# A change to a kernel

A Trainium2 kernel in Tile. Each change is traced through the code before it is run; then its result is given, and at the end why.

## The inputs

From the reference program:

~~~python
D_MODEL = 1024
BATCH = 1
SEQ = 512
DEPTH = 2
GRID_W = 64
CTX_LEN = 256
GDN_HEADS = 4
GDN_DK = 128
GDN_DV = 128
GDN_QK = GDN_HEADS * GDN_DK
GDN_V = GDN_HEADS * GDN_DV
GDN_CHUNK = 64
GDN_SHORT_CONV = 5
POOL_WINDOWS = (2, 4, 8, 16)
N_POOL = len(POOL_WINDOWS)
POOL_DIM = D_MODEL // 2
POOL_GROUP = POOL_DIM // N_POOL
E_K = GDN_QK
E_V = 2 * GDN_QK
E_GATE = E_V + GDN_V
E_POOL = E_GATE + GDN_V
E_SCAL = E_POOL + POOL_DIM
EVEN_IN = E_SCAL + 4 * GDN_HEADS
EVEN_MIX = GDN_V + POOL_DIM
SC_DIM = D_MODEL // 2
SC_WIDTH = 3
CF_DIM = D_MODEL // 2
CF_WIDTH = 31
ODD_IN = 3 * SC_DIM + 2 * CF_DIM
ODD_MIX = SC_DIM + CF_DIM
D_FF = ((8 * D_MODEL // 3 + 127) // 128) * 128
FFN_CONV = 3
ALPHA = (2 * DEPTH) ** 0.25
BETA = (8 * DEPTH) ** -0.25
LN_EPS = 1e-5
RMS_EPS = 1e-6
kernel_name = 'hybrid_gdn_pool_conv_diffusion_block'
_first_inputs = setup_inputs
_narrow_inputs = setup_inputs
~~~

The reference program's inputs, by name, type and shape:

~~~text
x: float32 [1, 512, 1024]
c: float32 [1, 1024]
ctx: float32 [1, 256, 1024]
c_ctx: float32 [1024]
ada_w: float32 [2, 1024, 6144]
ada_b: float32 [2, 6144]
ln_g: float32 [2, 2, 1024]
ln_b: float32 [2, 2, 1024]
even_w_in: float32 [1024, 2576]
even_w_out: float32 [1024, 1024]
gdn_conv_w: float32 [5, 1536]
gdn_a_log: float32 [2, 4]
gdn_dt_bias: float32 [2, 4]
gdn_norm_w: float32 [128]
pool_w: float32 [4, 128, 128]
pool_scale: float32 [512]
odd_w_in: float32 [1024, 2560]
odd_w_out: float32 [1024, 1024]
sconv_w: float32 [3, 512]
conf_conv_w: float32 [31, 512]
conf_ln_g: float32 [512]
conf_ln_b: float32 [512]
ffn_w_up: float32 [2, 1024, 5632]
ffn_conv_w: float32 [2, 3, 3, 2816]
ffn_w_down: float32 [2, 2816, 1024]
~~~

## The kernel

This version passes the check below. Parts that the changes do not touch are left out, as marked.

~~~python
import math
from contextlib import ExitStack
import concourse.bass as bass
import concourse.tile as tile
from concourse import mybir
from concourse._compat import with_exitstack
F32 = mybir.dt.float32
F32R = mybir.dt.float32r
AF = mybir.ActivationFunctionType
ALU = mybir.AluOpType
AX = mybir.AxisListType
P = 128
T = 512
C = 256
D = 1024
KD = D // P
H = 4
DFF = 2816
KF = DFF // P
NCH = 6
NCC = 2
ALPHA = 4.0 ** 0.25
LN_EPS = 1e-5
RMS_EPS = 1e-6
GW = 64
GR = T // GW
HALVES = ((0, 256), (256, 512))
WHOLE = ((0, 512),)
# ... lines 29 to 42 stand in the diff
SHARE_OUT = (0.35, 0.5)
SHARE_ODD = 0.1
SHARE_ADA = 0
# ... lines 46 to 52 stand in the diff
AHEAD = 3
ADA_FFN = 4
ADA0 = 2
ADA_RATE = 2
AHEAD_ODD = 4
BANKS = (4, 4)
EVEN_RINGS = ("0", "1")
# ... lines 60 to 67 stand in the diff
W1 = 1
W2 = 1
PD = 1
ADN = 3
REST_DVE = 0
LN_POOL = ()
LN_POOL_OUT = (3,)
LN_DVE = ()
OUT_ORDER = (0, 3, 1, 5, 6, 2, 7, 4)
FAR = 6
ODD = 'c0 c1 s0 c2 s1 c3 s2 s3'
PK, RAWS, SPLITS = 4, 4, 4
WK = [0, 1]
EARLY = 1
KT = 1
PIN_ADA = 0
BIG = ("p0", "p1", "late", "tmp")
BUFS = dict(p0=4, p1=4, late=4, tmp=5, kc=4, vc=2, vt=5, el=4, ec=2, mg=8, inv=10, z=3, at=2, n1=2, vn=2, kd=4, s0=2, s1=2,
            oo=8, osq=1, ada=4)
# ... lines 87 to 93 left out
def together(chains, n, each=None):
    active = []
    while chains or active:
        while chains and len(active) < n:
            active.append(chains.pop(0))
        for x in list(active):
            if next(x, 0) == 0:
                active.remove(x)
        if each:
            each()
class Kernel:
# ... lines 105 to 109 left out
    def pool(self, name, bufs=1, psum=False, ctx=None):
        kw = {"space": bass.MemoryType.PSUM} if psum else {}
        return (ctx or self.ctx).enter_context(self.tc.tile_pool(name=name, bufs=bufs, **kw))
    def constants(self):
        nc, a = self.nc, self.a
        cp = self.cp = self.pool("const")
        self.cvec = cp.tile([P, KD, 2], F32, name="cvec")
        nc.sync.dma_start(out=self.cvec, in_=a["cvec"])
        prm = cp.tile([P, a["prm"].shape[1]], F32, name="prm")
        nc.sync.dma_start(out=prm, in_=a["prm"])
        for name, (o, shape) in PARAMS.items():
            n = math.prod(shape)
            v = prm[:, o:o + n]
            if len(shape) == 2:
                v = v.rearrange("p (a b) -> p a b", b=shape[1])
            if len(shape) == 3:
                v = v.rearrange("p (a b c) -> p a b c", b=shape[1], c=shape[2])
            setattr(self, name, v)
        self.ones = cp.tile([P, P], F32, name="ones")
        nc.vector.memset(self.ones, 1.0)
        self.onesn = cp.tile([P, 2], F32, name="onesn")
        nc.vector.memset(self.onesn, 1.0 / D)
        self.eps = cp.tile([P, 2], F32, name="eps")
# ... lines 133 to 139 stand in the diff
        n = src.shape[-1]
        raw = self.wp.tile([P, PK * P], F32, tag="raw", bufs=RAWS, name="w_raw")
        self.nc.sync.dma_start(out=raw[:, :n], in_=src)
        return raw[:, :n]
    def piece(self, raw, ring=None, pin=False):
        nc = self.nc
        n = raw.shape[-1]
        tile_ = ring or (lambda nm: self.wp.tile([P, PK * P], F32R, tag=nm, bufs=SPLITS, name=nm))
        hi, lo = tile_("w_hi"), tile_("w_lo")
        r = nc.scalar.copy(out=hi[:, :n], in_=raw)
        if pin:
            self.tc.keep_in_program_order(r)
        self.nl += self.share
        eng = nc.vector if self.nl >= 1 else nc.gpsimd
        self.nl %= 1
        r = eng.tensor_tensor(out=lo[:, :n], in0=raw, in1=hi[:, :n].bitcast(F32), op=SUB)
        if pin:
            self.tc.keep_in_program_order(r)
# ... lines 158 to 161 left out
    def weights(self, src, ring=None):
        return [w for raw in self.raws(src) for w in self.piece(raw, ring)]
    def products(self, srcs, ring, first):
        srcs = list(srcs)
        ps = []
        ws, self.ready = self.ready, []
        n = max(len(ws), 1)
        del srcs[:len(ws)]
        ws += [self.weights(srcs.pop(0), ring if i >= n else None) for i in range(len(ws), first)]
        for c0, c1 in HALVES:
            for i, w in enumerate(ws):
                if c0 == 0:
                    ps.append(self.mm("half_ps"))
                self.gemm(ps[i][:, c0:c1], w, self.uh, self.ul, c0, c1)
        def take():
            if ps:
                return ps.pop(0)
            p = self.mm("prod_ps")
# ... lines 180 to 182 left out
    def gemm(self, o, ws, xh, xl, c0, c1, tick=None, ks=None, pin=False, clear=True):
        nc = self.nc
        n = len(xh) if ks else len(ws)
        for k in ks or range(n):
            if tick and k % PK == 0:
                tick()
            wh, wl = ws[k]
            for i, (w, x) in enumerate(((wh, xh), (wh, xl), (wl, xh))):
                r = nc.tensor.matmul(out=o, lhsT=w, rhs=x[k][:, c0:c1], start=clear and k == i == 0,
                                     stop=k == n - 1 and i == 2, skip_group_check=pin)
                if pin:
                    self.tc.keep_in_program_order(r)
# ... lines 195 to 197 left out
        return self.ps.tile([P, T], F32, tag=f"bank{r}", bufs=BANKS[int(r)], name=name)
    def mm(self, name="mm"):
        return self.bank(self.rings[0], name)
    def gd(self, name="gd"):
        return self.bank(self.rings[1], name)
    def start(self, km):
        nc, a = self.nc, self.a
        tags = [t for t in ("p0", "p1", "late", "ec", "el", "mg", "vt") for _ in range(self.bufs[t])]
        htags = [t for t in ("kc", "vc", "n1", "at", "s0", "s1", "kd", "vn", "oo") for _ in range(self.bufs[t])]
        half = lambda i, dt, nm: self.ep.tile([P, C], dt, tag=htags[i], bufs=self.bufs[htags[i]], name=nm)
        aw, xi, ci, wk = [], [], [], {}
        for g in range(4):
            for k in range(KD):
                t = tags.pop(0) if g < 3 or k < 4 else "ada"
                w = (self.ada_tile(0) if t == "ada" else self.big("ada_w", t)[:, 0:T] if t in BIG else
                     self.t2(t, "ada_w").rearrange("p a b -> p (a b)"))
                nc.sync.dma_start(out=w, in_=a["ada0"][g, :, k])
                aw.append(w)
            for k in (2 * g, 2 * g + 1):
                xi.append([self.ep.tile([P, C], F32, tag="inv", bufs=self.bufs["inv"], name="x_in") for _ in HALVES])
                for x, (c0, c1) in zip(xi[k], HALVES):
                    nc.sync.dma_start(out=x, in_=a["xT"][:, k, c0:c1])
                ci.append(half(k, F32, "c_in"))
                nc.sync.dma_start(out=ci[k], in_=a["ctxT"][:, k])
            if g in WK:
                i = WK.index(g) * PK * P
                wk[g] = [self.raw(a["even_in"][4 + m][:, i:i + PK * P]) for m in range(2)]
        nc.sync.dma_start(out=km, in_=a["even_k"])
        self.ch = [half(8 + k, F32R, "ch") for k in range(KD)]
# ... lines 227 to 232 stand in the diff
        nc.scalar.dma_start(out=raw[:, :, 0:16], in_=a["w_scal"])
        self.split(raw[:, :, 0:16], wsc[:, :, 0:16], wsc[:, :, 16:32])
        m0 = self.cp.tile([P, 16, 2], F32, name="m0")
        ws = [[], []]
        pc = self.gd("qkv_ps")
        pre = [(self.mm("qkv_ps"), pc[:, C * m:C * m + C]) for m in range(2)]
        psc = [self.gd("scal_ps")[0:32, 0:n] for n in (T, C)]
        def keys(k):
            for m in range(2):
                self.gemm(pre[m][0], ws[m], self.ah, self.al, 0, T, ks=(k,), pin=True)
                self.gemm(pre[m][1], ws[m], self.ch, self.cl, 0, C, ks=(k,), pin=True, clear=m == 0)
        def ada(g, ps, ks):
            for k in ks:
                q = 32 * (k % 4)
                r = nc.tensor.matmul(out=ps[q:q + 2, :], lhsT=cs[:, k, :], rhs=aw[8 * g + k],
                                     start=k < 4, stop=k >= 4, skip_group_check=True)
                if PIN_ADA:
                    self.tc.keep_in_program_order(r)
        for g in range(4):
            ps = self.mm("ada_ps")
            nc.vector.memset(ps, 0.0)
            ada(g, ps, range(4))
# ... lines 255 to 258 left out
            ada(g, ps, range(4, 8))
            rows = self.big("ada_rows")[:, 0:T]
            nc.scalar.copy(out=rows, in_=ps)
# ... lines 262 to 265 left out
            pt = self.gd("ada_t")
            for j in range(4):
                r = nc.tensor.matmul(out=pt[:, 2 * j:2 * j + 2], lhsT=rows[:, j * P:(j + 1) * P], rhs=self.sel2,
                                     start=True, stop=True)
                if PIN_ADA:
                    self.tc.keep_in_program_order(r)
            ptv = pt[:, 0:8].rearrange("p (s n w) -> p s n w", s=2, n=2)
            for s in range(2):
                dst = m0[:, 8 * s + 2 * g:8 * s + 2 * g + 2, :]
                b = self.mb0[:, 8 * s + 2 * g:8 * s + 2 * g + 2]
                nc.vector.scalar_tensor_tensor(out=dst, in0=ptv[:, s], scalar=float(s), in1=b.broadcast_to([P, 2, 2]),
                                               op0=ADD, op1=ADD)
            for k in (2 * g, 2 * g + 1):
                parts = [(x, 0, self.ah[k][:, c0:c1], self.al[k][:, c0:c1]) for x, (c0, c1) in zip(xi[k], HALVES)]
                for i, (x, w, h, l) in enumerate([*parts, (ci[k], 1, self.ch[k], self.cl[k])]):
                    nc.vector.tensor_scalar(out=x, in0=x, scalar1=m0[:, 8 + k, w:w + 1], scalar2=m0[:, k, w:w + 1],
                                            op0=MUL, op1=ADD)
                    self.split(x, h, l, nc.vector if i else None)
            if g in wk:
                for m in range(2):
                    ws[m] += self.piece(wk[g][m], pin=True)
        self.scalars(psc, wsc, 3)
        keys(6)
        keys(7)
        return pre, psc
    def scalars(self, ps, w, g):
        for k in (2 * g, 2 * g + 1):
            for o, xh, xl in zip(ps, (self.ah, self.ch), (self.al, self.cl)):
                for i, x in enumerate((xh, xl)):
                    r = self.nc.tensor.matmul(out=o, lhsT=w[:, k, 0:32], rhs=x[k], start=k == i == 0,
                                              stop=k == KD - 1 and i == 1)
# ... lines 297 to 316 stand in the diff
        self.nc.vector.tensor_tensor(out=t, in0=t, in1=self.mbias[:, i0:i0 + n], op=ADD)
        return t
    def modulation(self, j, sh, sc, tag):
        nc = self.nc
        cols = self.cp.tile([P, 4, KD], F32, name=f"cols_{tag}")
        g, b = self.lng[:, j], self.lnb[:, j]
        nc.vector.scalar_tensor_tensor(out=cols[:, 0], in0=sc, scalar=1.0, in1=g, op0=ADD, op1=MUL)
        nc.vector.scalar_tensor_tensor(out=cols[:, 1], in0=sc, scalar=1.0, in1=b, op0=ADD, op1=MUL)
        nc.vector.tensor_tensor(out=cols[:, 1], in0=cols[:, 1], in1=sh, op=ADD)
        nc.vector.tensor_scalar(out=cols[:, 2], in0=g, scalar1=ALPHA, scalar2=None, op0=MUL)
        nc.vector.tensor_scalar(out=cols[:, 3], in0=b, scalar1=ALPHA, scalar2=None, op0=MUL)
        return cols
    def ln_partial(self, z, st, c0, c1, first, eng=None):
        nc = self.nc
        if not st:
# ... lines 332 to 343 left out
    def ln_stats(self, st, rest, c0, c1, ones, res):
# ... lines 345 to 347 left out
        pe = self.gd("ln_e")
        def sums(x, y, last):
            for e, t in enumerate((x, y)):
                for i in range(n):
                    nc.tensor.matmul(out=pe[:, 2 * (n * e + i):2 * (n * e + i) + 2], lhsT=t[:, i * P:(i + 1) * P],
                                     rhs=ones, start=e == 0 and i == 0 and not last, stop=last,
                                     skip_group_check=True)
        def wide(x):
            d = self.tp.tile([P, 4, P], F32, tag="lnd", bufs=2, name="ln_d")
            nc.vector.tensor_tensor(out=d[:, 0:n], in0=self.ident[:, None, :].broadcast_to([P, n, P]),
                                    in1=x.broadcast_to([P, n, P]), op=MUL)
            o = self.gd("ln_w")[:, 0:w]
            nc.tensor.matmul(out=o, lhsT=self.ones, rhs=d[:, 0:n].rearrange("p a b -> p (a b)"), start=True, stop=True)
            res.append(o)
# ... lines 362 to 384 left out
    def split(self, x, h, l, eng=None):
        nc = self.nc
        nc.scalar.copy(out=h, in_=x)
        (eng or nc.gpsimd).tensor_tensor(out=l, in0=x, in1=h.bitcast(F32), op=SUB)
    def ln_apply(self, zs, st, rest, half, cols, uh, ul):
# ... lines 390 to 394 left out
        for i, (x, op) in enumerate(zip(list(res), (SUB, MUL))):
            y = x
            if far:
                y = self.tp.tile([P, C], F32, tag="lnw", bufs=2, name="ln_sb")
                nc.scalar.copy(out=y, in_=x)
            for n, k in enumerate(OUT_ORDER if uh is None else range(KD)):
# ... lines 401 to 414 left out
                else:
                    u = self.tp.tile([P, C], F32, tag="u", bufs=3, name="ln_u")
                    nc.scalar.activation(out=u, in_=z, func=AF.Identity, scale=self.cols[cols][:, 0, k:k + 1],
                                         bias=self.cols[cols][:, 1, k:k + 1])
# ... lines 419 to 423 left out
    def residual(self, cols):
        for k in range(KD):
            self.nc.scalar.activation(out=self.zs[k], in_=self.zs[k], func=AF.Identity, scale=cols[:, 2, k:k + 1],
                                      bias=cols[:, 3, k:k + 1])
            yield 1
    def out_proj(self, src, nk, xh, xl, gt, cols, uh, ul, ahead=0, between=None, ring=None, first=()):
        nc, zs = self.nc, self.zs
        odd = cols == 2
        for _ in self.late:
            pass
        self.share = SHARE_OUT[odd] if nk == KD else SHARE
        last = LAST[odd] if nk == KD else LAST_FFN
# ... lines 436 to 438 left out
        def tile_(m, ws, c0, c1, tick=None, ps=None):
            if ps is None:
                ps = self.mm("out_ps")[:, c0:c1]
                self.gemm(ps, ws, xh, xl, c0, c1, tick=tick)
            nc.vector.scalar_tensor_tensor(out=zs[m][:, c0:c1], in0=ps, scalar=gt[:, m:m + 1], in1=zs[m][:, c0:c1],
                                           op0=MUL, op1=ADD)
        part = [self.mm("out_ps") for _ in range(ahead)]
        for i in (0, 1):
            for m in range(ahead):
                w = self.piece(self.raw(src[m][:, i * PK * P:(i + 1) * PK * P]))
                self.gemm(part[m], [None] * (i * PK) + w, xh, xl, 0, T, ks=range(i * PK, (i + 1) * PK))
        for m in range(KD - last):
            if m < ahead:
# ... lines 452 to 455 left out
            if between:
                between(m)
        norm = []
        if nk != KD:
            self.share = SHARE_DOWN
        tick = lambda: norm and next(norm[0], 0)
        ms = list(range(KD - last, KD))
        keep = {}
        for half in HALVES:
            for m in ms:
                ws = keep.pop(m, None) or (self.weights(src[m], ring) if ring else load(m))
                tile_(m, ws, *half, tick)
                if m != ms[-1]:
                    self.ln_partial(zs[m], st, *half, False, nc.vector if nk == KD and PD else None)
                if half == HALVES[0] and (ring or m == ms[-1] and nk * P <= PK * SPLITS * P):
                    keep[m] = ws
                if between:
                    between(m)
            norm.append(self.ln_apply(zs, st, zs[ms[-1]], half, cols, uh, ul))
            ms.reverse()
            if half == HALVES[0]:
                self.ready = [self.weights(x) for x in first]
        together(norm, 1)
        self.share = SHARE
        if cols is not None:
            self.late = self.residual(self.cols[cols])
    def ffn(self, layer, gt, cols):
        nc = self.nc
        with ExitStack() as ctx:
            fp = self.pool(f"ffn{layer}", ctx=ctx)
            ring = lambda nm: fp.tile([P, T], F32R, tag="h", bufs=2 * (KF - KD), name=nm)
            temp = lambda i, nm: fp.tile([P, T], F32, tag=("acc", "hid")[i], bufs=2, name=nm)
            self.ada_tile = lambda k: fp.tile([P, T], F32, tag="ada", bufs=ADA_FFN, name="ada_w")
            hh, hl = list(self.ah), list(self.al)
            up = self.a["ffn_up"]
            if layer == 0:
                self.rings = RINGS_ADA
                self.share = SHARE_ADA
                self.crow_ps = [self.bank(r, "crow_ps") for r in "01"]
                for k, o in enumerate(self.crow_ps):
                    nc.scalar.copy(out=o, in_=self.crow[:, T * k:T * k + T])
            take = self.products([up[layer, KF * i + m] for m in range(KF) for i in range(2)], ring,
                                 FIRST[2 * layer])
            for m in range(KF):
                pa, pg = take(), take()
                if m >= KD:
                    hh.append(ring("hh"))
                    hl.append(ring("hl"))
                w = self.fconv[:, layer, m]
                acc = temp(0, "f_acc")
                nc.scalar.activation(out=acc, in_=pa, func=AF.Copy, scale=w[:, 4:5])
                av = acc.rearrange("p (r c) -> p r c", c=GW)
                sv = pa.rearrange("p (r c) -> p r c", c=GW)
                for dr in (-1, 0, 1):
                    for dc in (-1, 0, 1):
                        if dr == 0 and dc == 0:
                            continue
                        tap = 3 * (dr + 1) + dc + 1
                        r0, r1 = max(0, -dr), GR - max(0, dr)
                        q0, q1 = max(0, -dc), GW - max(0, dc)
                        o = av[:, r0:r1, q0:q1]
                        nc.vector.scalar_tensor_tensor(out=o, in0=sv[:, r0 + dr:r1 + dr, q0 + dc:q1 + dc],
                                                       scalar=w[:, tap:tap + 1], in1=o, op0=MUL, op1=ADD)
                nc.scalar.activation(out=acc, in_=acc, func=AF.Silu)
# ... lines 520 to 523 left out
                if layer == 0 and m >= ADA0:
                    self.ada_rest(int(ADA_RATE * (m + 1)) - int(ADA_RATE * m), True)
                if layer == 0 and m == KF - 1:
                    self.columns(1)
            def between(m):
                if layer == 0 and self.ada_next < 80:
                    self.ada_rest(min(ADN, 80 - self.ada_next), True)
                    if self.ada_next == 80:
                        self.columns(2)
            u = (None, None) if cols is None else (self.uh, self.ul)
            self.out_proj(self.a["ffn_down"][layer], KF, hh, hl, gt(), cols, *u, between=between)
            self.rings = RINGS
            self.crow_ps = None
    def even(self):
        nc, a = self.nc, self.a
        with ExitStack() as ctx:
            self.rings = EVEN_RINGS
            cp = self.pool("ctx", ctx=ctx)
            km = cp.tile([P, a["even_k"].shape[1]], F32, name="even_k")
            for name, (o, shape) in EVENS.items():
                v = km[:, o:o + math.prod(shape)]
                setattr(self, name, v if len(shape) == 1 else v.rearrange("p (a b) -> p a b", b=shape[1]))
            self.ep = self.pool("even", ctx=ctx)
            self.ada_tile = lambda k: self.ep.tile([P, T], F32, tag="ada", bufs=self.bufs["ada"], name="ada_w")
            first, scal = self.start(km)
# ... lines 549 to 561 stand in the diff
                t=lambda p: self.decays.__setitem__(p, self.decay(p)),
                n=lambda p: self.norms([ps[0], ps[1]] if p == 2 else [ps[p]]),
# ... lines 564 to 575 stand in the diff
                d=lambda p: together(self.gdn_out(p, ps[p]), 4),
            )
            for w in PLAN.split():
                steps[w[0]](int(w[1:]))
            for i, x in enumerate([*pooled, *self.gate]):
                self.split(x, self.ah[i], self.al[i], nc.vector if i % 2 else None)
        self.dbg("mixh", self.ah)
        self.dbg("mixl", self.al)
    def big(self, name, tag="tmp"):
        return self.ep.tile([P, T + 16], F32, tag=tag, bufs=self.bufs[tag], name=name)
    def t1(self, tag, name=None):
        return self.ep.tile([P, 2, P], F32, tag=tag, bufs=self.bufs[tag], name=name or tag)
    def t2(self, tag, name=None):
        return self.ep.tile([P, 4, P], F32, tag=tag, bufs=self.bufs[tag], name=name or tag)
    def gates(self, scal):
        nc, ep = self.nc, self.ep
        sm = lambda nm: ep.tile([P, NCH, 8], F32, name=f"sc_{nm}")
        s, y, e1, e2 = sm("s"), sm("y"), sm("e1"), sm("e2")
        self.beta, self.g = sm("beta"), sm("g")
        rows = [self.big("sc_rows")[0:32, 0:n] for n in (T, C)]
        for r, x in zip(rows, scal):
            nc.scalar.copy(out=r, in_=x)
        pt = self.gd("sc_t")
        for c in range(NCH):
            r, i = (rows[1], c) if c < NCC else (rows[0], c - NCC)
            nc.tensor.matmul(out=pt[:, 16 * c:16 * c + 16], lhsT=r[:, i * P:(i + 1) * P], rhs=self.id16[0:32],
                             start=True, stop=True)
        pv = pt[:, 0:NCH * 16].rearrange("p (c s) -> p c s", s=16)
        nc.vector.tensor_tensor(out=y, in0=pv[:, :, 8:16], in1=self.dtb[:, None, :].broadcast_to([P, NCH, 8]), op=ADD)
# ... lines 605 to 618 left out
        nc.scalar.activation(out=ea, in_=self.alog, func=AF.Exp)
        nc.vector.scalar_tensor_tensor(out=self.g, in0=q, scalar=-1.0, in1=ea[:, None, :].broadcast_to([P, NCH, 8]),
# ... lines 621 to 623 left out
        nc.vector.tensor_scalar(out=e1, in0=s, scalar1=0.0, scalar2=None, op0=ALU.min)
        nc.scalar.activation(out=e2, in_=s, func=AF.Abs)
        nc.scalar.activation(out=e1, in_=e1, func=AF.Exp)
# ... lines 627 to 629 left out
        nc.vector.tensor_tensor(out=self.beta, in0=e1, in1=e2, op=MUL)
        pc = self.gd("gc_ps")
        gf, gb = self.g[:, :, 0:4], self.g[:, :, 4:8]
        for i, (m, r) in enumerate(((0, gf), (1, gb), (2, gf), (3, gb))):
# ... lines 634 to 643 left out
        nc.vector.tensor_scalar(out=self.od, in0=self.ev, scalar1=-1.0, scalar2=1.0, op0=MUL, op1=ADD)
        self.dbg("beta", self.beta)
    def running(self):
        nc, ep = self.nc, self.ep
        big = lambda nm: self.big(nm)[0:8, 0:T]
        def reverse():
            ps = self.gd("rev_ps")
# ... lines 651 to 653 left out
        one = big("run_one")
        nc.gpsimd.memset(one, 1.0)
        nc.gpsimd.memset(one.rearrange("p (b i) -> p b i", i=16)[:, :, 0:1], 0.0)
        pb = self.gd("run_out")
        for c0, c1 in ((0, NCC), (NCC, NCH)):
            n = (c1 - c0) * P
            ps = self.gd("run_in")
            for c in range(c0, c1):
                nc.tensor.transpose(out=ps[0:8, (c - c0) * P:(c - c0 + 1) * P], in_=self.g[:, c], identity=self.ident)
            a, b = big("run_a")[:, 0:n], big("run_b")[:, 0:n]
            nc.vector.tensor_copy(out=a, in_=ps[0:8, 0:n])
            nc.vector.tensor_tensor_scan(out=b, data0=one[:, 0:n], data1=a, initial=0.0, op0=MUL, op1=ADD)
# ... lines 666 to 670 left out
            nc.vector.tensor_tensor(out=bv, in0=bv, in1=pr.broadcast_to([8, n // 64, 4, 16]), op=ADD)
# ... lines 672 to 674 left out
            for c in range(c0, c1):
                nc.tensor.transpose(out=pb[:, 8 * c:8 * c + 8], in_=a[:, (c - c0) * P:(c - c0 + 1) * P],
                                    identity=self.ident[0:8, 0:8])
        nc.vector.tensor_copy(out=self.g, in_=pb[:, 0:48].rearrange("p (c h) -> p c h", h=8))
        reverse()
    def qkv(self, m, lat, con, pre=None):
        nc, ep = self.nc, self.ep
        ws = pre or self.weights(self.a["even_in"][m])
        w = self.gconv[:, m]
        for x, h, l, n in ((con, self.ch, self.cl, C), (lat, self.ah, self.al, T)):
# ... lines 685 to 688 left out
            else:
                ps = self.mm("qkv_ps")
                self.gemm(ps[:, 0:n], ws, h, l, 0, n)
# ... lines 692 to 697 left out
            nc.scalar.activation(out=x, in_=x, func=AF.Silu)
    def hb(self, ap, n=P):
        return ap.broadcast_to([*ap.shape, n])
    def mask(self, m, n=4):
        return m[:, None, :].broadcast_to([P, n, P])
    def gd4(self, name):
        return self.gd(name).rearrange("p (q n) -> p q n", q=4)
# ... lines 705 to 707 left out
    def tokens(self, x, j, name):
        ps = self.gd4(name)
        for q in range(4):
            self.nc.tensor.transpose(out=ps[:, q], in_=self.chunk(x, 2 * j + q // 2, q % 2), identity=self.ident)
        return ps
    def lat(self, name, tag="tmp"):
        return [self.big(name, tag)[:, 0:T] for _ in range(2)]
    def con(self, tag):
        return [self.ep.tile([P, C], F32, tag=tag, bufs=self.bufs[tag], name=tag) for _ in range(2)]
    def small(self, name, shape, bufs=2):
# ... lines 718 to 724 left out
    def decay(self, p):
# ... lines 726 to 728 left out
        for j in range(3):
# ... lines 730 to 739 left out
            es.append(e)
        return es
    def systems(self, p, s):
# ... lines 743 to 747 left out
        for j in range(3):
# ... lines 749 to 760 left out
            s["m"].append(m)
        d16 = self.small("d16", [12, 16], 1)
        row = lambda m: m[:, None, :].broadcast_to([P, 12, 16])
# ... lines 764 to 780 left out
        for lv in range(3):
            nc.vector.tensor_scalar(out=bl[:, lv], in0=b2[:, 1], scalar1=self.od[:, lv:lv + 1], scalar2=None, op0=MUL)
            nc.vector.scalar_tensor_tensor(out=bl[:, lv], in0=b2[:, 0], scalar=self.ev[:, lv:lv + 1], in1=bl[:, lv],
# ... lines 784 to 786 left out
    def base_inverse(self, p, cb):
# ... lines 788 to 791 left out
        t5 = lambda nm: self.big(nm)[:, 0:T].rearrange("p (d r c) -> p d r c", d=2, r=16)
# ... lines 793 to 797 left out
        for r in range(14, -1, -1):
            m = 15 - r
            t = tm[w, :, 0:m * m].rearrange("p d (c i) -> p d c i", i=m)
            nc.vector.tensor_tensor(out=t, in0=a2[w, :, r, r + 1:16][:, :, None, :].broadcast_to([96, 2, m, m]),
# ... lines 802 to 816 left out
    def values(self, p, s):
# ... lines 818 to 822 left out
        for j in range(3):
# ... lines 824 to 826 left out
            s["vt"].append(vt)
    def inverses(self, p, s):
        s["g"] = [self.t2("mg", "g") for _ in range(3)]
        two = lambda x, c: x[c // 2][:, 2 * (c % 2):2 * (c % 2) + 2]
        return [self.inverse(two(s["m"], c), s["gc"][:, :, 2 * c:2 * c + 2], s["bl"][:, :, 2 * c:2 * c + 2],
                             two(s["g"], c)) for c in (0, 1, 2, 5, 3, 4)]
    def inverse(self, m, gc, bl, g):
# ... lines 834 to 836 left out
        mk4 = lambda m: mk(m)[:, None, :, :].broadcast_to([P, 2, 8, 16])
        gk = lambda k: gc[:, k][:, :, None, :].broadcast_to([P, 2, 8, 16])
        r1, r2, t = (self.t1("inv", nm) for nm in ("r1", "r2", "it"))
        for h in range(2):
            nc.vector.scalar_tensor_tensor(out=mk(r1[:, h]), in0=gc[:, 1, h][:, None, :].broadcast_to([P, 8, 16]),
# ... lines 842 to 844 left out
        for lv in range(3):
            pt = self.gd4("it_ps")
            for h in range(2):
                nc.tensor.matmul(out=pt[:, h], lhsT=m[:, h], rhs=r1[:, h], start=True, stop=True)
            if lv < 2:
                nc.vector.tensor_tensor(out=t, in0=pt[:, 0:2], in1=self.mask(self.lvl[:, lv], 2), op=MUL)
            else:
                nc.scalar.copy(out=t, in_=pt[:, 0:2])
# ... lines 853 to 861 left out
            for h in range(2):
                nc.tensor.transpose(out=ps[:, 2 + h], in_=g[:, h], identity=self.ident)
            yield 1
            for h in range(2):
                nc.vector.scalar_tensor_tensor(out=r1[:, h], in0=ps[:, 2 + h], scalar=bl[:, lv + 1, h:h + 1],
                                               in1=self.par[:, lv + 1], op0=MUL, op1=MUL)
            (nc.gpsimd if R2 else nc.vector).tensor_tensor(out=r2, in0=g, in1=self.mask(self.par[:, lv + 1], 2), op=MUL)
    def queries(self, p, s):
# ... lines 870 to 874 left out
        pn = self.gd("qn_ps")
        for h in range(2):
            sq = self.big("q_sq")[:, 0:T]
# ... lines 878 to 892 left out
    def gd2(self, name):
        return self.gd(name)[:, 0:2 * P].rearrange("p (h n) -> p h n", h=2)
    def recurrence(self, p, s):
        s["oo"], s["kd"] = {}, {}
        return [self.direction(p, s, d) for d in range(2)]
    def direction(self, p, s, d):
# ... lines 899 to 903 left out
        for i in range(NCH):
            c = order[d][i]
            j, q0 = c // 2, 2 * (c % 2)
            two = lambda x: x[j][:, q0:q0 + 2]
# ... lines 908 to 911 left out
            if i < NCH - 1:
                kds = s["kd"]
                if (d, c) not in kds:
                    for h in range(2):
                        nc.tensor.transpose(out=pk[:, 2 + h], in_=self.chunk(s["k"], c, h), identity=self.ident)
# ... lines 917 to 922 left out
            if i == 0:
                n1 = two(s["vt"])
            else:
# ... lines 926 to 928 left out
                n1 = self.t1("n1")
                for h in range(2):
                    nc.vector.scalar_tensor_tensor(out=n1[:, h], in0=pk[:, h],
                                                   scalar=self.eg[d][:, c, h0 + h:h0 + h + 1],
                                                   in1=s["vt"][j][:, q0 + h], op0=MUL, op1=SUB)
            yield 1
            ps = self.gd4("v_ps")
            for h in range(2):
                nc.tensor.matmul(out=ps[:, h], lhsT=z[:, h], rhs=n1[:, h], start=True, stop=True)
# ... lines 938 to 953 left out
            if c >= NCC:
# ... lines 955 to 963 left out
                if c not in oo:
                    oo[c] = self.t1("oo")
                    nc.scalar.copy(out=oo[c], in_=po)
# ... lines 967 to 979 left out
    def chunk_out(self, p, s, c, so):
# ... lines 981 to 991 left out
        ps = self.gd4("ot_ps")
        for h in range(2):
            nc.tensor.transpose(out=ps[:, h], in_=o[:, h], identity=self.ident)
# ... lines 995 to 999 left out
    def gating(self, h):
        ps = self.mm("gate_ps")
        self.gemm(ps, self.weights(self.a["even_in"][12 + h]), self.ah, self.al, 0, T)
        self.gate[h] = self.big("gate", "late")[:, 0:T]
        self.nc.scalar.activation(out=self.gate[h], in_=ps, func=AF.Silu)
    def pooling(self, g):
        nc = self.nc
        w = POOL_WINDOWS[g]
        ws = self.weights(self.a["even_in"][16 + g])
        ps = self.mm("pool_ps")
        self.gemm(ps, ws, self.ah, self.al, 0, T)
        b = self.big("pool_b")
        nc.gpsimd.memset(b[:, 0:8], 0.0)
        nc.gpsimd.memset(b[:, T + 8:T + 16], 0.0)
        nc.scalar.copy(out=b[:, 8:T + 8], in_=ps)
        s, n, step = b, T + 16, 1
        while step < w:
            q = self.big("pool_q")
            nc.gpsimd.tensor_tensor(out=q[:, 0:n - step], in0=s[:, 0:n - step], in1=s[:, step:n], op=ADD)
            s, n, step = q, n - step, 2 * step
        o = self.big("pool_o", "p0")[:, 0:T]
        u = 8 - w // 2
        nc.vector.scalar_tensor_tensor(out=o, in0=s[:, u:u + T], scalar=1.0 / w, in1=b[:, 8:T + 8], op0=MUL, op1=SUB)
        for t0, n, i0 in ((0, w // 2, 0), (T - w // 2 + 1, w // 2 - 1, 8)):
            if n:
                e = o[:, t0:t0 + n]
                nc.vector.tensor_tensor(out=e, in0=s[:, u + t0:u + t0 + n], in1=self.inv[:, g, i0:i0 + n], op=MUL)
                nc.vector.tensor_tensor(out=e, in0=e, in1=b[:, 8 + t0:8 + t0 + n], op=SUB)
        return o
    def pool_out(self, g, o):
        nc = self.nc
        ps = self.mm("pool_y")
        nc.tensor.matmul(out=ps, lhsT=self.poolw[:, g], rhs=o, start=True, stop=True)
        nc.scalar.activation(out=o, in_=ps, func=AF.Copy, scale=self.pools[:, g:g + 1])
    def odd(self):
# ... lines 1035 to 1037 left out
        with ExitStack() as ctx:
# ... lines 1039 to 1044 left out
            ring = lambda nm: op.tile([P, T], F32R, tag="w1", bufs=4 * max(LAST[1], FIRST[1] - 1), name=nm)
            cols = dict(c=lambda g: (16 + g, 12 + g), s=lambda g: (4 + g, 8 + g, g))
            take = self.products([a["odd_in"][i] for w in ODD.split() for i in cols[w[0]](int(w[1]))], ring, FIRST[1])
            def head(g):
# ... lines 1049 to 1054 left out
                nc.scalar.copy(out=z[:, 15:15 + T], in_=pa)
# ... lines 1056 to 1065 left out
            def taps(g, x, part):
# ... lines 1067 to 1077 left out
                cz.append(y)
                if g < 3:
                    self.ln_partial(y, st, 0, T, g == 0)
            def short(g):
                pc, ph = take(), take()
                sg = op.tile([P, T], F32, tag="sg", bufs=2, name="sc_sg")
                nc.scalar.copy(out=sg, in_=pc)
# ... lines 1085 to 1103 left out
                taps(g, x, 1)
                x = n
            short(3)
            res = []
            together([self.ln_stats(st, cz[3], 0, T, onesc, res)], 1)
            pm, pr = res
            for g in range(4):
                y = cz[g]
                nc.vector.tensor_tensor(out=y, in0=y, in1=pm, op=SUB)
                nc.vector.tensor_tensor(out=y, in0=y, in1=pr, op=MUL)
                nc.scalar.activation(out=y, in_=y, func=AF.Silu, scale=self.clg[:, g:g + 1], bias=self.clb[:, g:g + 1])
                self.split(y, mh[4 + g], ml[4 + g], nc.vector)
            self.dbg("mix1h", mh)
            self.rings = RINGS
            self.out_proj(a["odd_out"], KD, mh, ml, self.gt_m1, 2, self.uh, self.ul, ahead=AHEAD_ODD, ring=ring,
# ... lines 1119 to 1126 stand in the diff
            m = self.mods(32, 48, "mod_2")
            self.cols[1] = self.modulation(1, m[:, 0:8], m[:, 8:16], "m1")
            self.gt_m1, self.gt_f1 = m[:, 16:24], m[:, 40:48]
            self.cols[2] = self.modulation(2, m[:, 24:32], m[:, 32:40], "f1")
    def run(self):
        nc, a = self.nc, self.a
        self.share = SHARE_EVEN
        self.late = iter(())
        self.ready = []
        self.cols = {}
        self.constants()
        self.bufs = BUFS
        pa = self.pool("a")
        self.ah = [pa.tile([P, T], F32R, name=f"ah{k}") for k in range(KD)]
        self.al = [pa.tile([P, T], F32R, name=f"al{k}") for k in range(KD)]
        self.wp = self.pool("w")
        self.ps = self.pool("ps", psum=True)
        self.turn = {}
        self.even()
        if self.stop == "even":
            return
        self.rings = RINGS
        up = self.pool("u")
        self.uh = [up.tile([P, T], F32R, name=f"uh{k}") for k in range(KD)]
        self.ul = [up.tile([P, T], F32R, name=f"ul{k}") for k in range(KD)]
        self.tp = self.pool("tmp")
        zp = self.pool("z")
        self.zs = [zp.tile([P, T], F32, name=f"z{k}") for k in range(KD)]
# ... lines 1155 to 1172 stand in the diff
            return
        self.ffn(0, lambda: self.gt_f0, 1)
        self.dbg("xf0", self.zs)
        if self.stop == "ffn0":
            return
        self.odd()
        self.dbg("xm1", self.zs)
        if self.stop == "mix1":
            return
        self.ffn(1, lambda: self.gt_f1, None)
@with_exitstack
def body(ctx: ExitStack, tc: tile.TileContext, a, out, dbg=None, stop=None):
    Kernel(ctx, tc, a, out, dbg, stop).run()
def layout(inputs):
    import numpy as np
    f = {k: np.asarray(v) for k, v in inputs.items()}
    cc = np.ascontiguousarray
    def cols(w):
        return cc(w.reshape(-1, P).T)
    def tiles(w):
        k, m = w.shape
        return cc(w.reshape(k // P, P, m // P, P).transpose(2, 1, 0, 3).reshape(m // P, P, k))
    d = {}
    d["xT"] = cc(f["x"][0].T.reshape(KD, P, T).transpose(1, 0, 2))
    d["ctxT"] = cc(f["ctx"][0].T.reshape(KD, P, C).transpose(1, 0, 2))
    d["cvec"] = cc(np.stack([cols(f["c"][0]), cols(f["c_ctx"])], -1))
    d["crow"] = cc(f["c"])
# ... lines 1200 to 1206 stand in the diff
    d["odd_in"] = tiles(f["odd_w_in"])
    d["odd_out"] = tiles(f["odd_w_out"])
    d["ffn_up"] = cc(np.stack([tiles(w) for w in f["ffn_w_up"]]))
    d["ffn_down"] = cc(np.stack([tiles(w) for w in f["ffn_w_down"]]))
    i, j = np.arange(P)[:, None], np.arange(P)[None, :]
    one = np.float32
    wide = lambda x: np.broadcast_to(x.reshape(1, -1), (P, x.size))
    lv, pr, ev = [], [], []
    for s in (16, 32, 64):
        lv.append((i // (2 * s) == j // (2 * s)) & (i // s != j // s))
        pr.append((i // s == j // s) & np.where((i // s) % 2 == 0, j <= i, j >= i))
        ev.append((i // s) % 2 == 0)
    inv = np.ones((4, 16), one)
    for g, w in enumerate(POOL_WINDOWS):
        for n in range(w // 2):
            inv[g, n] = one(1) / one(n + w // 2)
        for n in range(w // 2 - 1):
# ... lines 1224 to 1233 stand in the diff
        lng=cols(f["ln_g"].reshape(-1)), lnb=cols(f["ln_b"].reshape(-1)),
        sconv=f["sconv_w"].T.reshape(4, P, 3).transpose(1, 0, 2),
        cconv=f["conf_conv_w"].T.reshape(4, P, 31).transpose(1, 0, 2), clg=cols(f["conf_ln_g"]),
        clb=cols(f["conf_ln_b"]), fconv=f["ffn_conv_w"].reshape(2, 9, KF, P).transpose(3, 0, 2, 1),
        normw=f["gdn_norm_w"][:, None], pools=cols(f["pool_scale"]), inv=wide(inv),
        tri=np.stack([i <= j, i >= j, i > j, i < j], 1), par=np.stack(pr, 1), lvl=np.stack(lv[:2], 1),
        blk=i // 16 == j // 16, rev=i + j == P - 1, poolw=f["pool_w"].transpose(1, 0, 2),
        id16=i % 16 == j[:, :16], up16=i % 16 < j[:, :16], low16=i % 16 > j[:, :16],
    )
    pack = lambda shapes: cc(np.concatenate([v[n].reshape(P, -1) for n, _ in shapes], 1, dtype=one))
    d["prm"], d["even_k"] = pack(PARAM_SHAPES), pack(EVEN_SHAPES)
    return d
def kernel(**inputs):
    import concourse.bacc as bacc
    import numpy as np
# ... lines 1249 to 1254 left out
    out = nc.dram_tensor("out_0_dram", (KD, P, T), F32, kind="ExternalOutput").ap()
# ... lines 1256 to 1259 left out
    return np.ascontiguousarray(y.reshape(1, D, T).transpose(0, 2, 1))
~~~

## The check

Each version is built for the chip and then run in the instruction-level simulator with its race detector on. The run must end, and the outputs must be finite and agree with the reference within bounds. A version can fail by a data race, a semaphore race, a deadlock, NaN or inf, wrong values, a read of memory that it has not written, or a refusal by the build. The simulator fills memory that was never written with NaN and refuses most reads of bytes that still belong to an earlier tile. Tile gives a tile its slot at its first write; tiles of one tag take their slots in the order in which the code first writes them, while other ready work may be reordered; a deadlock over slots is found when the kernel is built.

## Change 1, to the kernel above

~~~diff
--- before.py
+++ after.py
@@ -29,14 +29,14 @@
 POOL_WINDOWS = (2, 4, 8, 16)
 MUL, ADD, SUB = ALU.mult, ALU.add, ALU.subtract
 PARAM_SHAPES = (
-    ("ident", (P,)), ("sel2", (2,)), ("mb0", (16,)), ("gconv", (12, 5)), ("alog", (8,)), ("dtb", (8,)), ("ev", (3,)),
+    ("ident", (P,)), ("sel2", (2,)), ("sel6", (6,)), ("mb0", (16,)), ("gconv", (12, 5)), ("alog", (8,)), ("dtb", (8,)), ("ev", (3,)),
     ("mbias", (80,)), ("lng", (4, KD)), ("lnb", (4, KD)), ("sconv", (4, 3)),
     ("cconv", (4, 31)), ("clg", (4,)), ("clb", (4,)), ("fconv", (2, KF, 9)), ("normw", (1,)), ("pools", (4,)),
     ("inv", (4, 16)),
 )
 EVEN_SHAPES = (("tri", (4, P)), ("par", (3, P)), ("lvl", (2, P)), ("blk", (P,)), ("rev", (P,)), ("poolw", (4, P)),
                ("id16", (16,)), ("up16", (16,)), ("low16", (16,)))
-PLAN = 'b0 k0 k1 e0 q0 n0 e1 q1 v0 g0 i0 n1 v1 g1 x0 p0 p1 r1 p2 g2 w2 p3 w0 g3 w3 d0 w1 d1 a20'
+PLAN = 'b0 k0 k1 e0 q0 n0 e1 q1 v0 g0 i0 n1 v1 g1 x0 p0 p1 r1 p2 g2 w2 p3 w0 g3 a0 w3 d0 w1 d1'
 NI = 3
 NX = 4
 SHARE = 0.4
@@ -46,7 +46,7 @@
 SHARE_DOWN = 0.5
 LAST = (4, 4)
 LAST_FFN = 2
-ADE = 1
+NG = 6
 LATE2 = 3
 READY = (0, 2)
 FIRST = (3, 3, 3)
@@ -60,8 +60,7 @@
 RINGS = ("001", "1")
 RINGS_ODD = ("01", "1")
 RINGS_ADA = ("01", "1")
-AX0 = 12
-AX1 = 8
+ADA_EVERY = 3
 R2 = 1
 SHARE_EVEN = 0.1
 W0 = 0
@@ -133,7 +132,10 @@
         nc.vector.memset(self.eps[:, 0:1], LN_EPS)
         nc.vector.memset(self.eps[:, 1:2], RMS_EPS)
         self.mod = cp.tile([P, 2, 80], F32, name="mod")
-        self.ada_next = 0
+        self.mod0 = cp.tile([P, 24], F32, name="mod0")
+        self.csz = cp.tile([P, KD, 2 * NG], F32, name="csz")
+        self.quad = 0
+        self.ada_next = 24
         self.crow_ps = None
         self.crow = cp.tile([P, D], F32, name="crow")
     def raw(self, src):
@@ -227,6 +229,8 @@
         self.cl = [half(16 + k, F32R, "cl") for k in range(KD)]
         cs = self.cp.tile([P, KD, 2], F32, name="cs")
         nc.scalar.activation(out=cs, in_=self.cvec, func=AF.Silu)
+        nc.gpsimd.memset(self.csz, 0.0)
+        nc.gpsimd.tensor_copy(out=self.csz[:, :, NG:NG + 1], in_=cs[:, :, 0:1])
         raw, wsc = (self.ep.tile([P, C], dt, tag="z", bufs=self.bufs["z"], name=f"scal_{nm}") for nm, dt in
                     (("raw", F32), ("w", F32R)))
         raw, wsc = (x.rearrange("p (k m) -> p k m", k=KD) for x in (raw, wsc))
@@ -297,20 +301,51 @@
                     self.tc.keep_in_program_order(r)
     def ada_rest(self, n, pin=False):
         nc = self.nc
-        if self.ada_next == 0:
+        if self.ada_next == 24:
             nc.sync.dma_start(out=self.crow, in_=self.a["crow"].broadcast_to([P, D]))
             nc.scalar.activation(out=self.crow, in_=self.crow, func=AF.Silu)
         for i in range(self.ada_next, self.ada_next + n):
             for k in range(2):
                 w = self.ada_tile(k)
                 cs = slice(T * k, T * k + T)
-                nc.sync.dma_start(out=w, in_=self.a["ada1"][i][:, cs])
+                nc.sync.dma_start(out=w, in_=self.a["ada1"][i - 24][:, cs])
                 c = self.crow_ps[k] if self.crow_ps else self.crow[:, cs]
                 r = nc.vector.scalar_tensor_tensor(out=w, in0=w, scalar=1.0, in1=c, op0=MUL, op1=MUL,
                                                    accum_out=self.mod[:, k, i:i + 1])
                 if pin:
                     self.tc.keep_in_program_order(r)
         self.ada_next += n
+    def ada_quad(self):
+        nc = self.nc
+        n = self.quad
+        if n == 2 * NG:
+            return
+        self.quad += 1
+        if n == 0:
+            self.ada_ps = self.mm("ada_ps")
+            nc.vector.memset(self.ada_ps, 0.0)
+        g, k0 = n // 2, 4 * (n % 2)
+        ws = []
+        for k in range(k0, k0 + 4):
+            ws.append(self.ada_tile(k))
+            nc.sync.dma_start(out=ws[-1], in_=self.a["ada2"][g, :, k])
+        for q, w in enumerate(ws):
+            r = nc.tensor.matmul(out=self.ada_ps[32 * q:32 * q + NG, :], lhsT=self.csz[:, k0 + q, NG - g:2 * NG - g], rhs=w,
+                                 start=n == 0, stop=n == 2 * NG - 1, skip_group_check=True)
+            self.tc.keep_in_program_order(r)
+    def ada_columns(self):
+        nc = self.nc
+        while self.quad < 2 * NG:
+            self.ada_quad()
+        rows = self.big("ada_rows")[:, 0:T]
+        nc.scalar.copy(out=rows, in_=self.ada_ps)
+        pt = self.gd("ada_t")
+        for j in range(4):
+            nc.tensor.matmul(out=pt[:, NG * j:NG * j + NG], lhsT=rows[:, j * P:(j + 1) * P], rhs=self.sel6,
+                             start=True, stop=True)
+        nc.vector.tensor_tensor(out=self.mod0.rearrange("p (g j) -> p j g", j=4),
+                                in0=pt[:, 0:4 * NG].rearrange("p (j g) -> p j g", g=NG),
+                                in1=self.mbias[:, 0:24].rearrange("p (g j) -> p j g", j=4), op=ADD)
     def mods(self, i0, n, name):
         t = self.cp.tile([P, n], F32, name=name)
         self.nc.vector.tensor_tensor(out=t, in0=self.mod[:, 0, i0:i0 + n], in1=self.mod[:, 1, i0:i0 + n], op=ADD)
@@ -549,13 +584,11 @@
             self.dp = ctx.enter_context(self.tc.tile_pool(name="scratch", bufs=1, space=bass.MemoryType.DRAM))
             self.gate = [None] * H
             ps, pooled, self.decays = {}, [], {}
-            left = [[AX0, AX1]]
-            def each(i):
-                def f():
-                    if left[0][i] and self.ada_next < 24:
-                        left[0][i] -= 1
-                        self.ada_rest(1, True)
-                return f
+            turns = [0]
+            def each():
+                turns[0] += 1
+                if turns[0] % ADA_EVERY == 0:
+                    self.ada_quad()
             steps = dict(
                 k=lambda p: ps.__setitem__(p, self.keys(p, None if p else first)),
                 b=lambda p: self.gates(scal),
@@ -564,12 +597,12 @@
                 e=lambda p: self.systems(p, ps[p]),
                 v=lambda p: self.values(p, ps[p]),
                 q=lambda p: self.queries(p, ps[p]),
-                i=lambda p: together(self.inverses(p, ps[p]), NI),
-                r=lambda p: together(self.recurrence(p, ps[p]), 2, each(1)),
-                x=lambda p: together(self.recurrence(0, ps[0]) + self.inverses(1, ps[1]), NX, each(0)),
+                i=lambda p: together(self.inverses(p, ps[p]), NI, each),
+                r=lambda p: together(self.recurrence(p, ps[p]), 2, each),
+                x=lambda p: together(self.recurrence(0, ps[0]) + self.inverses(1, ps[1]), NX, each),
                 y=lambda p: together(self.inverses(0, ps[0]) + self.inverses(1, ps[1]), NX),
                 z=lambda p: together(self.recurrence(0, ps[0]) + self.recurrence(1, ps[1]), 4),
-                a=lambda n: self.ada_rest(n - self.ada_next, True),
+                a=lambda n: self.ada_columns(),
                 g=lambda h: self.gating(h),
                 p=lambda g: pooled.append(self.pooling(g)),
                 w=lambda g: self.pool_out(g, pooled[g]),
@@ -1119,8 +1152,8 @@
                           first=[a["ffn_up"][1, i * KF] for i in range(READY[1])])
     def columns(self, part):
         if part == 0:
-            m = self.mods(8, 16, "mod_0")
-            self.cols[0] = self.modulation(0, m[:, 0:8], m[:, 8:16], "f0")
+            m = self.mod0
+            self.cols[0] = self.modulation(0, m[:, 8:16], m[:, 16:24], "f0")
         if part == 1:
             self.gt_f0 = self.mods(24, 8, "mod_1")
         if part == 2:
@@ -1155,18 +1188,13 @@
         for k in range(KD):
             nc.sync.dma_start(out=self.zs[k], in_=a["xT"][:, k])
             nc.scalar.activation(out=self.zs[k], in_=self.zs[k], func=AF.Copy, scale=ALPHA)
-        self.gt_m0 = self.mods(0, 8, "mod_g")
+        self.gt_m0 = self.mod0[:, 0:8]
+        self.columns(0)
         with ExitStack() as ctx:
             ap = self.pool("ada", ctx=ctx)
-            self.ada_tile = lambda k: ap.tile([P, T], F32, tag="ada", bufs=6, name="ada_w")
-            def between(m):
-                if self.ada_next < 24:
-                    self.ada_rest(min(ADE, 24 - self.ada_next))
-                    if self.ada_next >= 24:
-                        self.columns(0)
             ring = lambda nm: ap.tile([P, T], F32R, tag="w", bufs=4 * LAST[0], name=nm)
             self.out_proj(a["even_out"], KD, self.ah, self.al, self.gt_m0, 0, self.uh, self.ul,
-                          ahead=AHEAD, ring=ring, between=between,
+                          ahead=AHEAD, ring=ring,
                           first=[a["ffn_up"][0, i * KF] for i in range(READY[0])])
         self.dbg("xm0", self.zs)
         if self.stop == "mix0":
@@ -1200,7 +1228,8 @@
     w0, w1 = f["ada_w"]
     sh, sc = w0[:, :D].reshape(KD, P, 4, 256), w0[:, D:2 * D].reshape(KD, P, 4, 256)
     d["ada0"] = cc(np.concatenate([sh, sc], -1).transpose(2, 1, 0, 3))
-    d["ada1"] = cc(np.concatenate([w0[:, 2 * D:], w1], 1).T.reshape(80, P, D))
+    d["ada2"] = cc(w0[:, 2 * D:5 * D].reshape(KD, P, NG, T).transpose(2, 1, 0, 3))
+    d["ada1"] = cc(np.concatenate([w0[:, 5 * D:], w1], 1).T.reshape(56, P, D))
     d["even_in"] = tiles(f["even_w_in"][:, :2560])
     d["w_scal"] = cc(f["even_w_in"][:, 2560:].reshape(KD, P, 16).transpose(1, 0, 2))
     d["even_out"] = tiles(np.roll(f["even_w_out"], 512, 0))
@@ -1224,10 +1253,12 @@
             t = T - w // 2 + 1 + n
             inv[g, 8 + n] = one(1) / one(T - (t - w // 2))
     sel = np.zeros((P, 2), one)
+    sel6 = np.zeros((P, NG), one)
     for q in range(4):
+        sel6[32 * q:32 * q + NG] = np.eye(NG)
         sel[32 * q, 0] = sel[32 * q + 1, 1] = 1
     v = dict(
-        ident=i == j, sel2=sel, mb0=cols(f["ada_b"][0, :2 * D]),
+        ident=i == j, sel2=sel, sel6=sel6, mb0=cols(f["ada_b"][0, :2 * D]),
         gconv=f["gdn_conv_w"].T.reshape(12, P, 5).transpose(1, 0, 2), alog=wide(f["gdn_a_log"]),
         dtb=wide(f["gdn_dt_bias"]), ev=np.concatenate(ev, 1),
         mbias=cols(np.concatenate([f["ada_b"][0, 2 * D:], f["ada_b"][1]])),
~~~

### Trace

1. The diff, hunk by hunk.
 - Params: `("sel6", (6,))` adds 6 fp32 columns. `PLAN` gets `a0` after `g3` and loses `a20`.
 - Constants: `ADE`, `AX0` and `AX1` go; `NG = 6` and `ADA_EVERY = 3` come.
 - `constants`: new tiles `mod0` [128,24] and `csz` [128,8,12]; `self.quad = 0`; `ada_next` starts at 24 instead of 0.
 - `start`: GpSimd memset and copy fill `csz`.
 - `ada_rest`: the `crow` load moves to `ada_next == 24`; the DRAM index becomes `i - 24`.
 - New `ada_quad` (one `mm` bank, four tiles of tag `ada`) and `ada_columns` (tag `tmp`, one `gd` bank, writes `mod0`).
 - `even`: `each` now calls `ada_quad`, and `i`, `r`, `x` use it; `a` calls `ada_columns`.
 - `columns(0)` and `gt_m0` read `mod0`; the `between` of the first `out_proj` and its `ada` pool tag go.
 - `layout`: `ada2` new, `ada1` cut to 56 blocks, `sel6` built.

2. Host shapes. `w0[:, 2 * D:5 * D]` is 1024 x 3072. Reshaped to (8,128,6,512) and transposed it is (6,128,8,512), so `a["ada2"][g, :, k]` is [128,512] and matches an `ada` tile. `ada1` holds 1024 + 6144 = 7168 columns = 56 x 128. Index `i - 24` runs 0..55 for i = 24..79. The shapes agree.

3. Does the sliding slice of `csz` select the right row? Column 6 holds the condition vector and the rest is zero. For g = 0 the slice 6:12 has it at row 0; for g = 3 the slice 3:9 has it at row 3; for g = 5 the slice 1:7 has it at row 5. Row g of each quadrant therefore accumulates group g alone.

4. PSUM flags in `ada_quad`. At n = 0 the four matmuls write partitions 0-5, 32-37, 64-69 and 96-101, each with `start=n == 0`. The Trainium skill's PSUM page says `first_mm` clears the bank on the quadrants written only, so the four starts do not clear each other. Trips n = 1..11 have no start and add. At n = 6, g = 3, k0 = 0, rows other than 3 receive zeros. At n = 11, g = 5, k0 = 4, stop is set. Partitions 6-31 of each quadrant hold the zeros from `nc.vector.memset(self.ada_ps, 0.0)`, so the whole-bank copy into `rows` meets no unwritten bytes.

5. Could the long-lived `ada_ps` starve its ring? In `even`, `EVEN_RINGS = ("0", "1")` and `BANKS = (4, 4)`, so `mm` has 4 slots. `ada_ps` is first written within `i0` and last read in `a0`; `values`, `gating`, `pooling` and `pool_out` then share the 3 others, evacuating each bank in the same step. The `gd` banks are on the other tag. No cycle shows in printed lines.

6. The `ada` tag has 4 slots and a quad fills 4. The next quad's DMAs wait for the previous quad's matmuls, which come earlier in PE order and of the `ada` tiles need only their own. The four initial `aw` tiles of that tag are consumed in `start`. This closes.

7. `ada_columns`: the while loop drains any quads left, so all 12 are done. `pt[:, 6j:6j+6]` is `rows` block j transposed against `sel6`, which has an identity at rows 32q..32q+5 and so sums the four quadrants. The output view `p (g j) -> p j g` puts group g, block j at column 4g + j, and `mbias` is read the same way. Column i is thus modulation block i. `gt_m0` takes 0:8, shift 8:16, scale 16:24, the former positions. VectorE has one PSUM input there, and `mbias` is in SBUF, which is legal. GpSimd touches only SBUF for `csz`.

8. Space: 24 + 96 + 384 = 504 bytes per partition are added to the constants, while 6 x 2048 bytes go from the later `ada` pool. Growth is small, so no sum is formed.

9. Who now makes the first call to `ada_rest`? Formerly it was the `each` closure in `even`, and `crow` was loaded there. Now `each` calls `ada_quad` and `a` calls `ada_columns`; neither touches `crow`. The removed `between` was the other early caller. The remaining printed callers are both in `ffn` with layer 0: after the taps for `m >= ADA0`, and in its `between`.

10. Who then writes `self.crow` before its first read? In `constants` it is only `cp.tile([P, D], F32, name="crow")`. Its writers are `nc.sync.dma_start(out=self.crow, ...)` and the Silu in place, both inside `ada_rest` under `if self.ada_next == 24`. The first call comes at m = 2 of the `ffn` loop. Before that loop, `ffn` for layer 0 runs `nc.scalar.copy(out=o, in_=self.crow[:, T * k:T * k + T])` for k = 0 and 1, into `crow_ps`. At that moment `ada_next` is still 24 and `crow` has no writer traced.

11. Could Tile's dependency tracking put the load first? The read is traced before the write, so the edge, if any, is write-after-read: it holds the DMA behind the copy. The copies therefore read 1024 fp32 per partition that nothing wrote. Then `c = self.crow_ps[k] if self.crow_ps else ...` multiplies by those banks, so the late load never reaches the products either. No printed line refills `crow_ps`; the left-out lines of `ffn` at 520-523 come after the copy.

12. Remaining counts: `ffn` adds 2 columns per m for m = 2..21, so 24 + 40 = 64. `between` runs 6 + 4 = 10 times at 3 each and covers the last 16 to reach 80. `columns(1)` needs 24..31, which are done. These would be sound if `crow` were valid.

13. Weighing. The new quad accumulation, its flags, its layout and its ring use close. The moved load of `crow` does not: on every schedule the ScalarE copies precede its first write. The forecast is a read of never-written memory at the two `crow_ps` copies; NaN in the modulation would only be its consequence.

Verdict before the run: it reads memory that it has not written, or goes out of bounds (chance of passing: 3 in 100).

### Result

The version read memory that it had not written, or went out of bounds.

~~~text
RuntimeError: Attempt to read data for sbuf tensor crow_72 (id: 14) accessed memory that's uninitialized
~~~

## Trying a fix

Step 10 found it: `crow_72` in the message is the tile named `crow`, which the `crow_ps` copies in `ffn` read unwritten. The load and its Silu must precede them; `run`, after `even`, does so without tying them to any column count.

~~~diff
--- before.py
+++ after.py
@@ -302,7 +302,4 @@
     def ada_rest(self, n, pin=False):
         nc = self.nc
-        if self.ada_next == 24:
-            nc.sync.dma_start(out=self.crow, in_=self.a["crow"].broadcast_to([P, D]))
-            nc.scalar.activation(out=self.crow, in_=self.crow, func=AF.Silu)
         for i in range(self.ada_next, self.ada_next + n):
             for k in range(2):
@@ -1189,4 +1186,6 @@
             nc.sync.dma_start(out=self.zs[k], in_=a["xT"][:, k])
             nc.scalar.activation(out=self.zs[k], in_=self.zs[k], func=AF.Copy, scale=ALPHA)
+        nc.sync.dma_start(out=self.crow, in_=a["crow"].broadcast_to([P, D]))
+        nc.scalar.activation(out=self.crow, in_=self.crow, func=AF.Silu)
         self.gt_m0 = self.mod0[:, 0:8]
         self.columns(0)
~~~

The load and the Silu are now traced once before `ffn`, so both copies read all 1024 written columns and depend on the Silu. No tile or bank is added, and `ada_rest` cannot overwrite `crow` later. The remaining risk is a wrong value in `mod0` or in the 56 blocks of `ada1`, which the first fault could have hidden; their layouts agree in the trace, so passing is likely. Chance of passing: 90 in 100.

The patched version passed the check.

The patched version passed, which confirms the missing load as the only fault that this check finds; it was not run on a chip. The patch cures it: `crow` is filled before the `crow_ps` copies, and the quad accumulation stays whole. It gives up the lazy load in `ada_rest`, so the DMA and the Silu are traced before the first `out_proj`. The `layer == 0` branch of `ffn`, ahead of the copies, is another place to mend.

## Why change 1 failed

Tile draws its dependencies from the order in which the code traces accesses, so a write traced after a read can only wait for that read and cannot supply its data. In the passing kernel the test was `== 0`, and the `each` closures and `a20` called `ada_rest` inside `even`, which kept the lazy load ahead of `ffn`.

A chip would meet the fault too (not run): by the code's order the banks would take whatever bytes SBUF held there, and every product into `self.mod` would be formed with those bytes.

The trace in hindsight. The forecast was right. Steps 9 to 11 decided it: who calls `ada_rest` first, and who writes `crow` before the copies. Step 9's "the other early caller" passes over `a20`, which also called `ada_rest` in `even`; nothing turns on it. Step 12's counts hold: 24 + 20 x 2 = 64, then 5 trips of 3 and one of 1 reach 80. Its 10 calls of `between` hold as well: `last` is `LAST_FFN` = 2, which gives 6 + 2 x 2, and the last 4 calls find nothing left, so its "at 3 each" is true of the first 5 calls only. The failing run could not test the values that steps 2 to 7 trace; the patched version keeps those lines and passed with them. Step 11 leans on omitted `ffn` lines only for later refills.

To carry over. When a change moves or removes early calls of a helper, and that helper fills a buffer lazily on its first call, check every other reader of the buffer for one that now comes before the first remaining call.
